# A change to a kernel

A Trainium2 kernel in raw Bass. Each change is traced through the code before it is run; then its result is given, and at the end why.

## The inputs

From the reference program:

~~~python
D_MODEL = 1024
BATCH = 1
SEQ = 1024
DEPTH = 2
GRID_W = 64
CTX_LEN = 256
N_EVEN = (DEPTH + 1) // 2
N_ODD = DEPTH // 2
EPS = 1e-6
ROPE_BASE = 10000.0
Q_BLOCK = 128
FFN_HIDDEN = ((8 * D_MODEL + 3 * 256 - 1) // (3 * 256)) * 256
HG_WIDTH = D_MODEL // 2
HG_HEAD_DIM = 128
HG_HEADS = HG_WIDTH // HG_HEAD_DIM
HG_CHUNK = 64
HY_WIDTH = D_MODEL - HG_WIDTH
HY_BANDS = 16
HY_EMB = 2 * HY_BANDS + 1
HY_FILTER_DIM = 64
HY_TARGET = 1e-2
HY_STEEP_PCT = 0.3
HY_GENTLE_PCT = 1.5
EVEN_IN = 5 * HG_WIDTH + 3 * HY_WIDTH
EVEN_OUT = HG_WIDTH + HY_WIDTH
DA_WIDTH = D_MODEL // 2
DA_HEAD_DIM = 64
DA_HEADS = DA_WIDTH // (2 * DA_HEAD_DIM)
DA_V_DIM = 2 * DA_HEAD_DIM
MLA_HEADS = 4
MLA_NOPE = 64
MLA_ROPE = 32
MLA_V = 128
MLA_Q_RANK = D_MODEL // 4
MLA_KV_RANK = D_MODEL // 8
ODD_IN = 3 * DA_WIDTH + MLA_Q_RANK + MLA_KV_RANK + MLA_ROPE
ODD_OUT = DA_HEADS * DA_V_DIM + MLA_HEADS * MLA_V
kernel_name = 'hybrid_hgrn2_hyena_diffattn_mla_dit'
~~~

The reference program's inputs, by name, type and shape:

~~~text
x: float32 [1, 1024, 1024]
c: float32 [1, 1024]
ctx: float32 [1, 256, 1024]
c_ctx: float32 [1024]
ada_w: float32 [2, 1024, 6144]
ada_b: float32 [2, 6144]
norm_mix_g: float32 [2, 1024]
norm_ffn_g: float32 [2, 1024]
ffn_w_gu: float32 [2, 1024, 5632]
ffn_w_down: float32 [2, 2816, 1024]
ev_w_in: float32 [1, 1024, 4096]
ev_w_out: float32 [1, 1024, 1024]
hg_lower_bound: float32 [1, 2, 512]
hg_out_norm_g: float32 [1, 128]
hy_short_w: float32 [1, 3, 1536]
hy_short_b: float32 [1, 1536]
hy_filt_w1: float32 [1, 33, 64]
hy_filt_b1: float32 [1, 64]
hy_filt_freq1: float32 [1, 64]
hy_filt_w2: float32 [1, 64, 64]
hy_filt_b2: float32 [1, 64]
hy_filt_freq2: float32 [1, 64]
hy_filt_w3: float32 [1, 64, 1024]
hy_skip: float32 [1, 512]
od_w_in: float32 [1, 1024, 1952]
od_w_out: float32 [1, 1024, 1024]
da_lambda: float32 [1, 4, 64]
da_subln_g: float32 [1, 128]
mla_q_norm_g: float32 [1, 256]
mla_w_uq: float32 [1, 256, 384]
mla_kv_norm_g: float32 [1, 128]
mla_w_ukv: float32 [1, 128, 768]
final_norm_g: float32 [1024]
~~~

## The kernel

This version passes the check below. Parts that the changes do not touch are left out, as marked.

~~~python
import math
from contextlib import ExitStack
import numpy as np
import concourse.bass as bass
from concourse import mybir
F32 = mybir.dt.float32
F32R = mybir.dt.float32r
ALU = mybir.AluOpType
ACT = mybir.ActivationFunctionType
AX = mybir.AxisListType
P = 128
D = 1024
KT = D // P
LAT, CTX = 1024, 256
TOK = LAT + CTX
NT = TOK // P
LT = LAT // P
# ... lines 18 to 26 left out
HW = 512
# ... lines 28 to 30 left out
LEVELS = 7
# ... lines 32 to 38 left out
V2_MIX, V2_FFN, V2_SW, V2_SB, V2_SKIP, V2_HG, V2_SUB, V2_QN, V2_KVN = 0, 16, 32, 68, 80, 84, 85, 86, 88
# ... lines 40 to 57 left out
def constants():
# ... lines 59 to 64 left out
    for L in (LAT, CTX):
        tt = np.linspace(0.0, 1.0, L, dtype=f)[:, None]
# ... lines 67 to 106 left out
    out["rope_da"] = np.ascontiguousarray(np.stack([np.tile(c, (2, 1)), np.tile(sn, (2, 1))], 1))
# ... lines 108 to 116 left out
class Steps:
    def __init__(self, eng, sem):
        self.eng, self.sem, self.base, self.k = eng, sem, 0, 0
    def done(self, ins):
        ins.then_inc(self.sem, 1)
        self.k += 1
    def settle(self):
        self.eng.wait_ge(self.sem, self.base + self.k)
    def link(self, ins):
        self.done(ins)
        self.settle()
    def enter(self, i, per):
        self.saved, self.per = self.base + self.k, per
        self.base, self.k = self.saved + i * per, 0
# ... lines 131 to 137 stand in the diff
            return ctx.enter_context(nc.semaphore(name))
        fence = ctx.enter_context(nc.sbuf_tensor("fence", [P, 212000 - 128], mybir.dt.uint8))
# ... lines 140 to 142 left out
        class Area:
            def __init__(self, at):
                self.at = at
            def __call__(self, name, shape, dt=F32):
                n = int(np.prod(shape[1:])) * size[dt]
                t = nc.alloc_sbuf_tensor_at(name, shape, dt, offset=self.at)
# ... lines 149 to 156 left out
        ident = keep("ident", [P, P])
        ones = keep("ones", [P, P])
        vc1 = keep("vc1", [P, V1_ROWS])
        vc2 = keep("vc2", [P, V2_ROWS])
# ... lines 161 to 164 left out
        lam = keep("lam", [P, 8])
# ... lines 166 to 171 left out
        ALL = ctx.enter_context(nc.psum_tensor("ALL", [P, 8 * 512], F32))
        PS = [ALL[:, b * 1536:(b + 1) * 1536] for b in range(2)]
        PM = ALL[:, 3072:4096]
# ... lines 175 to 182 left out
        def enter(eng, name):
            if BEFORE[name]:
                eng.wait_ge(phase_done, BEFORE[name])
# ... lines 186 to 192 stand in the diff
            "in0": slab_in(T["ev_w_in"][0]), "out0": slab_in(T["ev_w_out"][0]),
            "in1": slab_in(T["od_w_in"][0]), "out1": slab_in(T["od_w_out"][0]),
# ... lines 195 to 197 left out
        def sp_slab(sp, n, src, dst=None):
            b, use = n
            sp.wait_ge(w_ready[b], use)
            sp.dma_start(raw[b][:] if dst is None else dst(b), src).then_inc(raw_full[b], 16)
        def sp_linear(sp, name, src, slabs):
# ... lines 203 to 222 left out
        def pool_slab(pool, b, n, freed):
            pool.wait_ge(raw_full[b], 16 * (n + 1) if isinstance(n, int) else n * 16 + 16)
# ... lines 225 to 302 left out
        def norm_pairs(dve, name):
            z = NORMS.index(name)
            n = LAT if len(norm_chunks(name)) == 2 else TOK
            for p in range(NP):
# ... lines 307 to 309 left out
                dve.tensor_tensor(ntmp[p % 2][:, :n], square(2 * p)[:, :n], square(2 * p + 1)[:, :n], ALU.add).then_inc(s_pair, 1)
        def norm_act(act, st, name, split=True):
# ... lines 312 to 320 left out
            act.activation(nrs[:, :n], nrs[:, :n], ACT.Exp, scale=-0.5).then_inc(s_root, 1)
# ... lines 322 to 339 left out
        def norm_dve(dve, st, name):
# ... lines 341 to 345 left out
            def scale(k):
# ... lines 347 to 487 left out
        fspec = scratch["fspec"]
# ... lines 489 to 669 left out
        def in0_sp(sp):
            src = w_src["in0"]
# ... lines 672 to 699 left out
        def in0_dve(dve, st):
            enter(dve, "in0")
            with dve.Fori(0, A1) as i:
                st.enter(i, 4 * KT)
                for b in range(2):
                    dve.wait_ge(aw_full[b], i * 16 + (AW0 + 1) * 16)
                    dve.wait_ge(apart_used[b], i)
                    for k in range(KT):
                        for seg in range(2):
                            w, c, dst = aw1[b][:, k, :], csc[:, k, seg:seg + 1], apart[b][:, seg, :]
# ... lines 710 to 752 left out
        def mix_act(act, l, n):
            enter(act, f"mix{l}")
            with act.Fori(0, KT // 2) as i:
                for b in range(2):
                    act.wait_ge(m_full[b], 16 * (l * (KT // 2) + i + 1))
                    act.activation(AH[:, i * 2 + b, :n], mst[b][:, :n], ACT.Copy).then_inc(m_high[b], 1)
# ... lines 759 to 834 left out
        def ffn_act(act, l):
# ... lines 836 to 838 left out
            def up(g, par, u):
                for j in range(2):
# ... lines 841 to 845 left out
                    act.activation(HH[:, par * 2 + j, :n], hid[:, :n], ACT.Copy).then_inc(hh_there, 1)
# ... lines 847 to 853 left out
        def ffn_dve(dve, l):
# ... lines 855 to 867 left out
            def dn(u):
                for k in range(KT):
                    b = k % 2
                    dve.wait_ge(acc_full[b], u + k // 2 + 1)
                    gated_add(dve, PS[b], k, lambda seg: mod[:, l * 48 + 40 + k, seg:seg + 1], n).then_inc(acc_free[b], 1)
# ... lines 873 to 880 left out
                dve.wait_ge(acc_free[b], use + 6 * FG)
# ... lines 882 to 898 stand in the diff
        is_used = [sem(f"is_used{b}") for b in range(2)]
        spec_there = sem("spec_there")
# ... lines 901 to 919 stand in the diff
                sp.dma_start(fsl[b][:], fspec[LT + b]).then_inc(ds_full[b], 16)
            for n, (seg, th, kk) in enumerate(INV):
                b, use = n % 2, n // 2
                sp.wait_ge(spec_full[b], LT // 2 + 1) if use == 0 else sp.wait_ge(is_used[b], use)
# ... lines 924 to 964 stand in the diff
                dve.wait_ge(spec_full[b], use + 1)
                st.done(dve.tensor_tensor(ftmp[0][:], ur, fr, ALU.mult))
                st.done(dve.tensor_tensor(ftmp[1][:], ui, fi, ALU.mult))
                st.done(dve.tensor_tensor(ftmp[2][:], ur, fi, ALU.mult))
                st.link(dve.tensor_tensor(ftmp[3][:], ui, fr, ALU.mult))
                dve.sem_inc(spec_read[b], 1)
# ... lines 971 to 1029 stand in the diff
                pe.wait_ge(ds_full[b], use * 32 + 32)
                pe.wait_ge(spec_read[b], use)
                n = len(tts)
                for q in range(2):
                    for m, tt in enumerate(tts):
                        ins = pe.matmul(PS[b][:, q * 512:(q + 1) * 512], dslab[b][:, q, m, :], uTok[:, tt, :],
# ... lines 1036 to 1040 left out
            for b in range(CT):
                forward(b, LT // 2, range(LT, NT))
# ... lines 1043 to 1049 stand in the diff
                    pe.wait_ge(y_read, 1)
# ... lines 1051 to 1057 stand in the diff
                                        stop=(kk == count - 1 and q == 1), skip_group_check=True)
                st.link(ins) if kk == count - 1 else ins.then_inc(is_used[b], 1)
                if kk == count - 1:
                    pe.sem_inc(y_full, 1)
# ... lines 1062 to 1078 left out
        UPD = 3
# ... lines 1080 to 1084 left out
        GROUPS = [(d, list(zip(ORDER[d], ORDER[d][1:]))[g * UPD:(g + 1) * UPD])
                  for g in range((NT - 1) // UPD) for d in range(2)]
        NG = len(GROUPS)
# ... lines 1088 to 1100 left out
        def halves(ap, l):
            return ap.rearrange("p (n a h) -> p n a h", a=2, h=1 << l)
# ... lines 1103 to 1120 stand in the diff
            def load(dst, h, tile, full):
                sp.dma_start(dst, zT[of(h, 1, tile)]).then_inc(full, 16)
# ... lines 1123 to 1127 left out
            with sp.Fori(0, HEADS - 1) as i:
# ... lines 1129 to 1138 left out
                sp.dma_start(mixT[i], gtmp[:]).then_inc(mo_stored, 16)
            sp.wait_ge(mo_there, HEADS)
            sp.dma_start(mixT[HEADS - 1], gtmp[:]).then_inc(mo_stored, 16)
        def hgrn_act(act, st):
            enter(act, "hgrn")
            def turned(h, g):
                act.wait_ge(kd_turned, of(h, NG, g + 1))
                if g >= 2:
                    act.wait_ge(upd_full, of(h, NG, g - 1))
                act.activation(kdTok[g % 2][:].rearrange("p n c -> p (n c)"), KD_ACC, ACT.Copy).then_inc(kd_tok, 1)
            def start(h):
                act.wait_ge(gh_full, of(h, 32, 48))
                if h[1]:
                    act.wait_ge(gq_used, of(h, 1, 0))
                st.link(act.activation(gk[:], gz[:], ACT.Abs))
                st.link(act.activation(gk[:], gk[:], ACT.Exp, scale=-1.0))
                act.activation(gk[:], gk[:], ACT.Ln, bias=1.0).then_inc(softp, 1)
                act.wait_ge(log_there, of(h, 1, 1))
                act.activation(gk[:], gz[:], ACT.Exp, scale=-1.0).then_inc(k_there, 1)
                act.wait_ge(cum_there, of(h, 1, 1))
                st.done(act.activation(gdec[:, 0, :], gcum[:, 0, P - 1::P], ACT.Exp))
                st.done(act.activation(gdec[:, 1, :], gcum[:, 1, 0::P], ACT.Exp))
                st.settle()
            def body(h):
                for s in range(1, NS):
                    act.wait_ge(arg_there, of(h, NS, s if s == 1 else s + 1))
                    act.activation(garg[s % 2][:], garg[s % 2][:], ACT.Exp).then_inc(fac_there, 1)
                    if s == 1:
                        act.wait_ge(arg_there, of(h, NS, 2))
                        act.activation(glog[:], glog[:], ACT.Exp).then_inc(kdec_there, 1)
                        act.wait_ge(v_turned, of(h, 1, 1))
                        act.activation(vTok[:].rearrange("p n c -> p (n c)"), PS[1][:, 0:TOK], ACT.Copy).then_inc(v_tok, 1)
                    if s >= 3:
                        turned(h, s - 3)
                act.wait_ge(qk_there, of(h, NS, NS - 1))
                act.activation(garg[0][:], gcum[:], ACT.Exp).then_inc(qdec_there, 1)
                for g in range(NS - 3, NG):
                    turned(h, g)
                act.wait_ge(gg_full, of(h, 16, 16))
                act.activation(gg[:], gg[:], ACT.Silu).then_inc(gate_there, 1)
            def end(h):
                act.wait_ge(o_full, of(h, 1, 1))
                st.done(act.activation(gqe[0][:], PS[0][:, 0:TOK], ACT.Square))
                st.done(act.activation(gtmp[:], PS[0][:, 0:TOK], ACT.Copy))
                st.settle()
                act.sem_inc(osq_there, 1)
# ... lines 1185 to 1191 stand in the diff
            enter(pool, "hgrn")
            PER = 4 * LEVELS + 2
# ... lines 1194 to 1224 left out
        def hgrn_dve(dve, st):
# ... lines 1226 to 1231 left out
            def start(h):
                dve.wait_ge(softp, of(h, 1, 1))
                st.done(dve.scalar_tensor_tensor(glog[:], gz[:], 0.0, gk[:], ALU.min, ALU.subtract))
                st.link(dve.scalar_tensor_tensor(gz[:], gz[:], 0.0, gk[:], ALU.max, ALU.add))
                dve.sem_inc(log_there, 1)
                st.done(dve.tensor_tensor_scan(gcum[:, 0, :], keepm[:], glog[:, 0, :], 0.0, ALU.mult, ALU.add))
                st.link(dve.tensor_tensor_scan(gcum[:, 1, ::-1], keepm[:], glog[:, 1, ::-1], 0.0, ALU.mult, ALU.add))
                dve.sem_inc(cum_there, 1)
                dve.wait_ge(k_there, of(h, 1, 1))
                st.link(dve.tensor_tensor(gke[0][:], gk[:, 0, :], gk[:, 1, :], ALU.add))
                dve.sem_inc(qk_there, 1)
            def factors(h, s):
                l = s - 1
                dve.wait_ge(fac_there, of(h, LEVELS, s))
                if s >= 2:
                    dve.wait_ge(step_full, of(h, NS, s - 1))
# ... lines 1248 to 1254 left out
            def collect(h, s):
                mask = lmask[:, s, :].unsqueeze(1).broadcast_to([P, NT, P])
                dst = attn if s == 0 else gtmp
                dve.wait_ge(step_full, of(h, NS, s + 1))
                if s == 1:
                    dve.wait_ge(mo_stored, of(h, 16, 0))
# ... lines 1261 to 1265 left out
            def states(h, g):
                d, pairs = GROUPS[g]
                dve.wait_ge(upd_full, of(h, NG, g + 1))
# ... lines 1269 to 1272 left out
            def body(h):
                dve.wait_ge(gq_full, of(h, 16, 16))
                for s in range(1, NS):
                    factors(h, s)
                    if s == 1:
                        dve.wait_ge(kdec_there, of(h, 1, 1))
                        st.link(dve.tensor_tensor(glog[:], glog[:], gk[:], ALU.mult))
                        dve.sem_inc(kd_there, 1)
                    collect(h, s - 1)
                    if s >= 4:
                        states(h, s - 4)
                dve.wait_ge(qdec_there, of(h, 1, 1))
                for d in range(2):
                    st.done(dve.tensor_tensor(garg[0][:, d, :], garg[0][:, d, :], gq[:], ALU.mult))
                st.settle()
                dve.sem_inc(gq_used, 1)
                collect(h, NS - 1)
                for g in range(NS - 4, NG):
                    states(h, g)
                dve.sem_inc(state_there, 1)
            def end(h):
                dve.wait_ge(oroot, of(h, 1, 1))
                st.link(dve.tensor_tensor(gtmp[:], gtmp[:], groot[:], ALU.mult))
# ... lines 1296 to 1302 stand in the diff
            def step(h, s):
                pe.wait_ge(qk_there, of(h, NS, s + 1))
                if s == 1:
                    pe.wait_ge(v_tok, of(h, 1, 1))
                if s >= 2:
                    pe.wait_ge(step_read, of(h, NS, s - 1))
# ... lines 1309 to 1313 left out
            def turn(h, g):
                d, pairs = GROUPS[g]
                pe.wait_ge(kd_there, of(h, 1, 1))
                pe.wait_ge(kd_tok, of(h, NG, g))
# ... lines 1318 to 1320 left out
            def update(h, g):
                pe.wait_ge(kd_tok, of(h, NG, g + 1))
                pe.wait_ge(upd_read, of(h, NG, g))
# ... lines 1324 to 1355 left out
            pe.wait_ge(oss_full, HEADS)
            leave(pe)
        ta = Area(AREA)
        aq, ak, av = ta("aq", [P, TOK]), ta("ak", [P, TOK]), ta("av", [P, TOK])
        qr, kr = ta("qr", [P, LAT]), ta("kr", [P, TOK])
# ... lines 1361 to 1364 left out
        vtk = ta("vtk", [P, NT, P])
        od = ta("od", [P, LT, P])
        amo = ta("amo", [P, LAT])
        rope_da, rope_mla = ta("rope_da", [P, 2, LAT]), ta("rope_mla", [96, 2, LAT])
# ... lines 1369 to 1372 left out
        at_full, ah_full, ah_used = sem("at_full"), sem("ah_full"), sem("ah_used")
        rot_full, qk_rot, kctx_there = sem("rot_full"), sem("qk_rot"), sem("kctx_there")
        vt_full, vt_there = sem("vt_full"), sem("vt_there")
        s_full, s_max, p_done, pd_there, t_full, pt_ready, pv_full, o_read = (
            sem("s_full"), sem("s_max"), sem("p_done"), sem("pd_there"), sem("t_full"), sem("pt_ready"), sem("pv_full"), sem("o_read"))
        od_sq, od_root, od_there, od_turned, amo_stored = (
            sem("od_sq"), sem("od_root"), sem("od_there"), sem("od_turned"), sem("amo_stored"))
        lat_in, lat_sq, lat_ss, lat_root, kr_zero, kr_rot = (
            sem("lat_in"), sem("lat_sq"), sem("lat_ss"), sem("lat_root"), sem("kr_zero"), sem("kr_rot"))
        mq_full, mq_copied = sem("mq_full"), sem("mq_copied")
        N_TAB = 4
        DU, MU = 2 * LT, LT
        def attn_sp(sp):
            enter(sp, "attn")
            for k in range(2):
                sp.dma_start(cqn[:, k, :], zT[12 + k]).then_inc(lat_in, 16)
            sp.dma_start(ckvn[:], zT[14]).then_inc(lat_in, 16)
            for dst, name in ((rope_da, "rope_da"), (rope_mla, "rope_mla"), (rot_da, "rot_da"), (rot_mla, "rot_mla")):
                sp.dma_start(dst[:], T[name]).then_inc(at_full, 16)
            sp.wait_ge(kr_zero, 1)
            sp.dma_start(krr[64:96, :], zT[15][64:96, :]).then_inc(lat_in, 16)
            with sp.Fori(0, 4) as h:
                sp.wait_ge(qk_rot, h * 2)
                sp.wait_ge(kctx_there, h)
                sp.wait_ge(vt_full, h)
                sp.dma_start(aq[:], zT[h]).then_inc(ah_full, 16)
                sp.dma_start(ak[:], zT[h + 4]).then_inc(ah_full, 16)
# ... lines 1400 to 1406 stand in the diff
        OUT = slice(7 * 512, 7 * 512 + P)
        def tiles_pe(pe, sb, tb, J, parts):
            for i in range(LT + 2):
                if i < LT:
                    pe.wait_ge(p_done, sb + i * J)
                    for j in range(J):
                        lo, hi = parts[j]
                        chunks = FULL_CHUNKS if j == 0 else [(256, 512), (768, 512), (0, 256)]
                        for at, w in chunks:
                            if j and at == 0:
                                pe.wait_ge(s_max, sb + i * J + 1)
                            ins = pe.matmul(ALL[:, j * TOK + at:j * TOK + at + w], qr[lo:hi, i * P:(i + 1) * P],
                                            kr[lo:hi, at:at + w], start=True, stop=True, skip_group_check=True)
# ... lines 1420 to 1439 left out
        def tiles_act(act, sb, tb, J, scale):
            for i in range(LT + 1):
                for j in range(J):
                    if i < LT:
                        act.wait_ge(s_full, sb + (i + 1) * J)
                        act.wait_ge(s_max, sb + (i * J + j + 1))
                        act.wait_ge(pd_there, tb + i)
                        act.activation(prob[j][:], ALL[:, j * TOK:(j + 1) * TOK], ACT.Exp, bias=amax[:, 2 + j:3 + j],
                                       scale=scale, accum_out=rsum[:, i * J + j:i * J + j + 1]).then_inc(p_done, 1)
                if i >= 1:
                    t = i - 1
                    for m, (s0, n, col) in enumerate(TURN):
                        act.wait_ge(t_full, tb * 3 + (t * 3 + m + 1))
                        if t >= 2:
                            act.wait_ge(pv_full, tb + t - 1)
                        act.activation(probT[t % 2][:, s0 * P:(s0 + n) * P], ALL[:, col:col + n * P],
                                       ACT.Copy).then_inc(pt_ready, 1)
        def tiles_dve(dve, st, sb, tb, J, scale):
            for i in range(LT + 2):
                if 1 <= i <= LT:
# ... lines 1460 to 1466 left out
                    if J == 2:
                        st.done(ins)
                        c1 = slice(t * J + 1, t * J + 2)
# ... lines 1470 to 1472 left out
                if i < LT:
                    for j in range(J):
# ... lines 1475 to 1477 left out
                        dve.tensor_scalar(amax[:, 2 + j:3 + j], amax[:, j:j + 1], -scale, None, ALU.mult).then_inc(s_max, 1)
                if i >= 2:
                    t = i - 2
                    dve.wait_ge(pv_full, tb + t + 1)
                    dve.tensor_copy(od[:, t, :], ALL[:, OUT]).then_inc(o_read, 1)
            dve.wait_ge(o_read, tb + LT)
        def tile_steps(J):
            return LT * (1 + J) + (2 * LT if J == 2 else 0)
        def attn_pe(pe, st):
# ... lines 1487 to 1494 left out
            for at, w in LAT_CHUNKS:
# ... lines 1496 to 1521 stand in the diff
                ins.then_inc(mq_full, 1)
# ... lines 1523 to 1542 stand in the diff
            enter(act, "attn")
            for k, dst in enumerate((pd[0], pd[1], probT[0])):
                act.wait_ge(lat_in, 64)
                act.activation(dst[:], cqn[:, k, :] if k < 2 else ckvn[:], ACT.Square).then_inc(lat_sq, 1)
            act.wait_ge(lat_ss, 1)
            st.done(act.activation(prob[0][:], PS[0][:, 0:TOK], ACT.Ln, bias=eps_col[:, 0:1], scale=1.0 / 256))
            st.link(act.activation(prob[1][:], PS[1][:, 0:TOK], ACT.Ln, bias=eps_col[:, 0:1], scale=1.0 / 128))
            for b in range(2):
# ... lines 1551 to 1586 stand in the diff
            st.done(dve.tensor_tensor(arot[:acc.shape[0], 0:LAT], acc, tab[:, 1, :], ALU.mult))
            st.link(dve.tensor_tensor(dst, src, tab[:, 0, :], ALU.mult))
            return dve.tensor_tensor(dst, dst, arot[:acc.shape[0], 0:LAT], ALU.add)
        def attn_dve(dve, st):
# ... lines 1591 to 1595 left out
            for k in range(2):
                st.done(dve.scalar_tensor_tensor(cqn[:, k, :], cqn[:, k, :], vc2[:, V2_QN + k:V2_QN + k + 1], prob[0][:],
                                                 ALU.mult, ALU.mult))
            st.link(dve.scalar_tensor_tensor(ckvn[:], ckvn[:], vc2[:, V2_KVN:V2_KVN + 1], prob[1][:], ALU.mult, ALU.mult))
            dve.wait_ge(kr_rot, 1)
# ... lines 1601 to 1633 stand in the diff
        xo_there = [sem(f"xo_there{b}") for b in range(2)]
        out_stored = [sem(f"out_stored{b}") for b in range(2)]
        out_rows = out.rearrange("a (t p) d -> (a t) p d", p=P)
        def final_dve(dve, st):
# ... lines 1638 to 1640 left out
            with dve.Fori(0, LT // 2) as i:
                st.enter(i, 2)
                for b in range(2):
                    cols = bass.ds(i * (2 * P) + b * P, P)
# ... lines 1645 to 1659 left out
        def final_act(act, st):
            norm_act(act, st, "final", split=False)
            with act.Fori(0, LT // 2) as i:
                for b in range(2):
                    act.wait_ge(tile_turned[b], NT // 2 + i + 1)
                    act.wait_ge(out_stored[b], i * 16)
                    act.activation(xrow[b][:], PS[b][:, 0:D], ACT.Copy).then_inc(tile_read[b], 1)
# ... lines 1667 to 1761 left out
def kernel(**inputs):
# ... lines 1763 to 1774 left out
    scratch = {n: nc.dram_tensor(n + "_dram", s, _mybir.dt.float32, kind="Internal").ap() for n, s in SCRATCH.items()}
# ... lines 1776 to 1778 left out
~~~

## The check

Each version is built for the chip and then run in the instruction-level simulator with its race detector on. The run must end, and the outputs must be finite and agree with the reference within bounds. A version can fail by a data race, a semaphore race, a deadlock, NaN or inf, wrong values, a read of memory that it has not written, or a refusal by the build. The simulator fills memory that was never written with NaN and refuses most reads of bytes that still belong to an earlier tile. The race detector takes semaphore waits and drains, with what follows from them, as order. Queue order serves between TensorE's matmuls and transposes, except in the row-tile case below; on another engine it does not order a compute instruction's write after an earlier compute instruction's read, whatever the distance. It also counts as data races, when nothing orders them, two engines on one PSUM bank and 32-partition quadrant, reads included; two matmuls from different row tiles of one tiling mode into one bank and quadrant; and two Pool instructions in which different Q7 cores both read or both write the same 16 partitions, the cores being counted from each operand's start partition. A wait on an engine's compute instruction covers its earlier compute instructions. Most reads of SBUF or PSUM bytes last written under another tensor's name are refused, padding included.

## Change 1, to the kernel above

~~~diff
--- before.py
+++ after.py
@@ -131,7 +131,7 @@
     def leave(self, n):
         assert self.k == self.per, (self.k, self.per)
         self.base, self.k = self.saved + n * self.per, 0
-SCRATCH = {"fspec": (NT, P, 2, HW), "zT": (32, P, TOK), "mixT": (KT, P, TOK), "uT": (4, P, TOK + 4)}
+SCRATCH = {"fspec": (NT, P, 2, HW), "zT": (32, P, TOK), "mixT": (KT, P, TOK)}
 def build(nc, T, out, scratch):
     with ExitStack() as ctx:
         def sem(name):
@@ -186,7 +186,6 @@
         def leave(eng, last=None):
             eng.sem_inc(phase_done, 1)
         zT, mixT = scratch["zT"], scratch["mixT"]
-        uT_s = scratch["uT"]
         def slab_in(w, k_rows=D):
             return w.rearrange("(k p) n -> p k n", p=P)
         w_src = {
@@ -882,17 +881,16 @@
             leave(dve)
         PADW = TOK + 4
         ha = Area(AREA)
-        zp = [ha(f"zp{j}", [P, PADW]) for j in range(3)]
-        cv = [ha(f"cv{j}", [P, PADW]) for j in range(3)]
-        UTOK_AT = ha.at
+        Z = ha("Z", [P, 5, PADW])
+        U = ha("U", [P, 4, PADW])
         uTok = ha("uTok", [P, NT, HW])
         Y = ha("Y", [P, 2, NT, HW])
         dslab = [ha(f"dslab{b}", [P, 2, LT, P]) for b in range(2)]
         fsl = [ha(f"fsl{b}", [P, 2, HW]) for b in range(2)]
         ftmp = [ha(f"ftmp{j}", [P, HW]) for j in range(4)]
-        yT = nc.alloc_sbuf_tensor_at("yT", [P, 4, TOK], F32, offset=UTOK_AT)
-        hz_full, hz_used = sem("hz_full"), sem("hz_used")
-        u_there, u_turned, u_stored, utok_there = sem("u_there"), sem("u_turned"), sem("u_stored"), sem("utok_there")
+        hz_full = [sem(f"hz_full{b}") for b in range(2)]
+        hz_used = sem("hz_used")
+        u_there, u_turned, utok_there = sem("u_there"), sem("u_turned"), sem("utok_there")
         ds_full = [sem(f"ds_full{b}") for b in range(2)]
         spec_full = [sem(f"spec_full{b}") for b in range(2)]
         spec_read = [sem(f"spec_read{b}") for b in range(2)]
@@ -901,19 +899,27 @@
         y_full, y_read = sem("y_full"), sem("y_read")
         fo_there, fo_stored = sem("fo_there"), sem("fo_stored")
         SEGS = ((0, 1, LAT), (LAT, LAT + 3, CTX))
+        WINDOWS = ((512, 0, 1), (512, 512, 513), (CTX, LAT, LAT + 3))
         INV = [("lat", th, kk) for th in range(2) for kk in range(LT)] + [("ctx", 0, kk) for kk in range(CT)]
+        def result(n, c):
+            S, w = n % 2, WINDOWS[n][0]
+            return PS[S][:, c * 512:c * 512 + w] if c < 3 else PM[:, S * 512:S * 512 + w]
         def hyena_sp(sp):
             enter(sp, "hyena")
-            with sp.Fori(0, 4) as c:
-                sp.wait_ge(hz_used, c)
+            for c in range(4):
+                if c >= 2:
+                    sp.wait_ge(hz_used, c - 1)
                 for j, tile in ((0, 24), (1, 28)):
                     for t0, p0, w in SEGS:
-                        sp.dma_start(zp[j][:, p0:p0 + w], zT[c + tile][:, t0:t0 + w]).then_inc(hz_full, 16)
+                        sp.dma_start(Z[:, c % 2 * 2 + j, p0:p0 + w], zT[c + tile][:, t0:t0 + w]).then_inc(hz_full[c % 2], 16)
             with sp.Fori(0, LT // 2) as i:
                 for b in range(2):
                     sp.wait_ge(spec_read[b], i)
                     sp.dma_start(dslab[b][:].rearrange("p q k c -> p q (k c)"), T["dft_lat"][i * 2 + b]).then_inc(ds_full[b], 16)
                     sp.dma_start(fsl[b][:], fspec[i * 2 + b]).then_inc(ds_full[b], 16)
+                sp.wait_ge(hz_used, i + 4)
+                for t0, p0, w in SEGS:
+                    sp.dma_start(Z[:, 0, p0:p0 + w], zT[i + 20][:, t0:t0 + w]).then_inc(hz_full[0], 16)
             for b in range(CT):
                 sp.wait_ge(spec_read[b], LT // 2)
                 sp.dma_start(dslab[b][:, :, 0:CT, :].rearrange("p q k c -> p q (k c)"), T["dft_ctx"][b]).then_inc(ds_full[b], 16)
@@ -924,41 +930,32 @@
                 w = min(512, LAT if seg == "lat" else CTX)
                 flat = dslab[b][:].rearrange("p q k c -> p (q k c)")[:, 0:2 * w].rearrange("p (q w) -> p q w", q=2)
                 sp.dma_start(flat, T["inv_" + seg][th, kk]).then_inc(ds_full[b], 16)
-            sp.wait_ge(u_turned, 4)
-            sp.wait_ge(u_stored, 64)
-            with sp.Fori(0, 4) as c:
-                sp.wait_ge(hz_used, c + 4)
-                for t0, p0, w in SEGS:
-                    sp.dma_start(zp[2][:, p0:p0 + w], zT[c + 20][:, t0:t0 + w]).then_inc(hz_full, 16)
-                sp.dma_start(cv[2][:], uT_s[c]).then_inc(hz_full, 16)
-        def zero_pads(dve, st, bufs):
-            for t in bufs:
-                for c0, c1 in ((0, 1), (LAT + 1, LAT + 3), (PADW - 1, PADW)):
-                    st.done(dve.memset(t[:, c0:c1], 0.0))
+        def zero_pads(dve, st):
+            for c0, c1 in ((0, 1), (LAT + 1, LAT + 3), (PADW - 1, PADW)):
+                st.done(dve.memset(Z[:, 0:4, c0:c1], 0.0))
             st.settle()
         def short_conv(dve, st, dst, src, tile):
             inner = slice(1, PADW - 1)
             def col(tap):
-                return vc2[:, V2_SW + tap * 12 + tile:V2_SW + tap * 12 + tile + 1] if isinstance(tile, int) else \
-                    vc2[:, bass.ds(tile + (V2_SW + tap * 12), 1)]
+                return vc2[:, bass.ds(tile + (V2_SW + tap * 12), 1)]
             bias = vc2[:, bass.ds(tile + V2_SB, 1)]
             st.link(dve.tensor_scalar(dst[:, inner], src[:, inner], col(1), bias, ALU.mult, ALU.add))
             st.link(dve.scalar_tensor_tensor(dst[:, inner], src[:, 0:PADW - 2], col(0), dst[:, inner], ALU.mult, ALU.add))
             st.link(dve.scalar_tensor_tensor(dst[:, inner], src[:, 2:PADW], col(2), dst[:, inner], ALU.mult, ALU.add))
         def hyena_dve(dve, st):
             enter(dve, "hyena")
-            zero_pads(dve, st, zp + cv[2:])
-            with dve.Fori(0, 4) as c:
-                st.enter(c, 7)
-                dve.wait_ge(hz_full, c * 64 + 64)
-                short_conv(dve, st, cv[0], zp[0], c + 4)
-                short_conv(dve, st, cv[1], zp[1], c + 8)
-                dve.sem_inc(hz_used, 1)
-                dve.wait_ge(u_turned, c)
-                dve.wait_ge(u_stored, c * 16)
-                st.link(dve.tensor_tensor(cv[2][:, 1:PADW - 1], cv[0][:, 1:PADW - 1], cv[1][:, 1:PADW - 1], ALU.mult))
-                dve.sem_inc(u_there, 1)
-                st.leave(4)
+            zero_pads(dve, st)
+            with dve.Fori(0, 2) as i:
+                st.enter(i, 2 * 7)
+                for b in range(2):
+                    c = i * 2 + b
+                    dve.wait_ge(hz_full[b], i * 64 + 64)
+                    short_conv(dve, st, U[:, c, :], Z[:, b * 2, :], c + 4)
+                    short_conv(dve, st, Z[:, 4, :], Z[:, b * 2 + 1, :], c + 8)
+                    dve.sem_inc(hz_used, 1)
+                    st.link(dve.tensor_tensor(U[:, c, 1:PADW - 1], U[:, c, 1:PADW - 1], Z[:, 4, 1:PADW - 1], ALU.mult))
+                    dve.sem_inc(u_there, 1)
+                st.leave(2)
             def spectrum(b, use, kk):
                 ur, ui = PS[b][:, 0:512], PS[b][:, 512:1024]
                 fr, fi = fsl[b][:, 0, :], fsl[b][:, 1, :]
@@ -971,59 +968,45 @@
                 st.done(dve.tensor_tensor(Y[:, 0, kk, :], ftmp[0][:], ftmp[1][:], ALU.add))
                 st.link(dve.tensor_tensor(Y[:, 1, kk, :], ftmp[2][:], ftmp[3][:], ALU.subtract))
             with dve.Fori(0, LT // 2) as i:
-                st.enter(i, 12)
+                st.enter(i, 12 + 3)
                 for b in range(2):
                     spectrum(b, i, i * 2 + b)
+                dve.wait_ge(hz_full[0], i * 32 + (128 + 32))
+                short_conv(dve, st, Z[:, i + 1, :], Z[:, 0, :], i + 0)
+                dve.sem_inc(hz_used, 1)
                 st.leave(LT // 2)
             for b in range(CT):
                 spectrum(b, LT // 2, LT + b)
             dve.sem_inc(spec_there, 1)
-            dve.wait_ge(y_read, 3)
-            with dve.Fori(0, 4) as c:
-                st.enter(c, 7)
-                dve.wait_ge(hz_full, c * 48 + (4 * 64 + 48))
-                short_conv(dve, st, cv[0], zp[2], c)
-                for t0, p0, w in SEGS:
-                    st.done(dve.scalar_tensor_tensor(cv[2][:, p0:p0 + w], cv[2][:, p0:p0 + w], vc2[:, bass.ds(c + V2_SKIP, 1)],
-                                                     yT[:, c, t0:t0 + w], ALU.mult, ALU.add))
+            for n, (w, t0, p0) in enumerate(WINDOWS):
+                dve.wait_ge(y_full, n + 1)
+                for c in range(4):
+                    st.done(dve.scalar_tensor_tensor(U[:, c, p0:p0 + w], U[:, c, p0:p0 + w],
+                                                     vc2[:, V2_SKIP + c:V2_SKIP + c + 1], result(n, c), ALU.mult, ALU.add))
                 st.settle()
-                dve.wait_ge(fo_stored, c * 16)
-                for t0, p0, w in SEGS:
-                    st.done(dve.tensor_tensor(cv[1][:, t0:t0 + w], cv[2][:, p0:p0 + w], cv[0][:, p0:p0 + w], ALU.mult))
-                st.settle()
+                dve.sem_inc(y_read, 1)
+                st.link(dve.tensor_tensor(U[:, :, p0:p0 + w], U[:, :, p0:p0 + w], Z[:, 1:5, p0:p0 + w], ALU.mult))
                 dve.sem_inc(fo_there, 1)
-                dve.sem_inc(hz_used, 1)
-                st.leave(4)
             leave(dve)
         def hyena_act(act, st):
             enter(act, "hyena")
             with act.Fori(0, 4) as c:
-                act.wait_ge(u_there, c + 1)
-                act.dma_start(uT_s[c], cv[2][:]).then_inc(u_stored, 16)
                 act.wait_ge(u_turned, c + 1)
                 act.activation(uTok[:, :, bass.ds(c * P, P)], PS[0][:, 0:TOK].rearrange("p (t c) -> p t c", c=P),
                                ACT.Copy).then_inc(utok_there, 1)
-            for n, (w, t0) in enumerate(((512, 0), (512, 512), (CTX, LAT))):
-                act.wait_ge(y_full, n + 1)
-                S = n % 2
-                for c in range(4):
-                    src = PS[S][:, c * 512:c * 512 + w] if c < 3 else PM[:, S * 512:S * 512 + w]
-                    st.done(act.activation(yT[:, c, t0:t0 + w], src, ACT.Copy))
-                st.settle()
-                act.sem_inc(y_read, 1)
-            with act.Fori(0, 4) as c:
-                act.wait_ge(fo_there, c + 1)
-                act.dma_start(mixT[c + 4], cv[1][:, 0:TOK]).then_inc(fo_stored, 16)
-            act.wait_ge(fo_stored, 64)
+            for n, (w, t0, p0) in enumerate(WINDOWS):
+                act.wait_ge(fo_there, n + 1)
+                act.dma_start(mixT[4:8].rearrange("k p t -> p k t")[:, :, t0:t0 + w], U[:, :, p0:p0 + w]).then_inc(fo_stored, 16)
+            act.wait_ge(fo_stored, 16 * len(WINDOWS))
             leave(act)
         def hyena_pe(pe, st):
             enter(pe, "hyena")
-            with pe.Fori(0, 4) as c:
+            for c in range(4):
                 pe.wait_ge(u_there, c + 1)
                 pe.wait_ge(utok_there, c)
                 for tt in range(NT):
                     at = tt * P + (1 if tt < LT else 3)
-                    ins = pe.transpose(PS[0][:, tt * P:(tt + 1) * P], cv[2][:, at:at + P], ident[:])
+                    ins = pe.transpose(PS[0][:, tt * P:(tt + 1) * P], U[:, c, at:at + P], ident[:])
                 ins.then_inc(u_turned, 1)
             pe.wait_ge(utok_there, 4)
             def forward(b, use, tts):
@@ -1043,7 +1026,7 @@
             pe.wait_ge(spec_there, 1)
             for n, (seg, th, kk) in enumerate(INV):
                 b, use = n % 2, n // 2
-                S = th
+                window = th if seg == "lat" else 2
                 w = min(512, LAT if seg == "lat" else CTX)
                 count = LT if seg == "lat" else CT
                 if seg == "ctx" and kk == 0:
@@ -1051,7 +1034,7 @@
                 pe.wait_ge(ds_full[b], 32 * (LT // 2 + 1) + 16 * (use + 1))
                 flat = dslab[b][:].rearrange("p q k c -> p (q k c)")
                 for c in range(4):
-                    acc = PS[S][:, c * 512:c * 512 + w] if c < 3 else PM[:, S * 512:S * 512 + w]
+                    acc = result(window, c)
                     for q in range(2):
                         ins = pe.matmul(acc, Y[:, q, kk + (0 if seg == "lat" else LT), c * P:(c + 1) * P],
                                         flat[:, q * w:(q + 1) * w], start=(kk == 0 and q == 0),
@@ -1103,18 +1086,15 @@
         HEADS = 4
         def of(h, per, c):
             return h[0] * per + (h[1] * per + c)
-        def each_head(eng, st, start, body, end, steps):
-            start((0, 0))
+        def heads_in_turn(eng, st, body, seam, steps):
             with eng.Fori(0, HEADS - 1) as i:
                 if st:
                     st.enter(i, steps)
                 body((i, 0))
-                start((i, 1))
-                end((i, 0))
+                seam((i, 0), (i, 1))
                 if st:
                     st.leave(HEADS - 1)
             body((0, HEADS - 1))
-            end((0, HEADS - 1))
         def hgrn_sp(sp):
             enter(sp, "hgrn")
             sp.dma_start(lmask[:], T["levelmask"]).then_inc(gh_full, 16)
@@ -1185,7 +1165,12 @@
                 act.wait_ge(oss_full, of(h, 1, 1))
                 st.link(act.activation(groot[:], PS[1][:, 0:TOK], ACT.Ln, bias=eps_col[:, 0:1], scale=1.0 / P))
                 act.activation(groot[:], groot[:], ACT.Exp, scale=-0.5).then_inc(oroot, 1)
-            each_head(act, st, start, body, end, 7)
+            def seam(h, following):
+                start(following)
+                end(h)
+            start((0, 0))
+            heads_in_turn(act, st, body, seam, 7)
+            end((0, HEADS - 1))
             act.wait_ge(mo_stored, 16 * HEADS)
             leave(act)
         def hgrn_pool(pool):
@@ -1296,7 +1281,12 @@
                 dve.wait_ge(gate_there, of(h, 1, 1))
                 st.link(dve.scalar_tensor_tensor(gtmp[:], gtmp[:], vc2[:, V2_HG:V2_HG + 1], gg[:], ALU.mult, ALU.mult))
                 dve.sem_inc(mo_there, 1)
-            each_head(dve, st, start, body, end, 5 + 3 * LEVELS + 1 + 1 + 2 * LEVELS + 2 + NG * UPD + 2)
+            def seam(h, following):
+                start(following)
+                end(h)
+            start((0, 0))
+            heads_in_turn(dve, st, body, seam, 5 + 3 * LEVELS + 1 + 1 + 2 * LEVELS + 2 + NG * UPD + 2)
+            end((0, HEADS - 1))
             leave(dve)
         def hgrn_pe(pe, st):
             enter(pe, "hgrn")
@@ -1400,7 +1390,7 @@
                 sp.dma_start(av[:], zT[h + 8]).then_inc(ah_full, 16)
             uq = T["mla_w_uq"][0].rearrange("(k p) n -> p k n", p=P)
             with sp.Fori(0, 4) as h:
-                sp.wait_ge(ah_used, h + 4)
+                sp.wait_ge(vt_full, h + 4)
                 sp.dma_start(wuq[:], uq[:, :, bass.ds(h * 96, 96)]).then_inc(ah_full, 16)
                 sp.dma_start(wukv[:], T["mla_w_ukv"][0][:, bass.ds(h * 192, 192)]).then_inc(ah_full, 16)
         TURN = [(0, 4, 5 * 512), (4, 4, 6 * 512), (8, 2, 7 * 512 + P)]
@@ -1496,26 +1486,35 @@
                 ins = pe.matmul(PM[:96, at:at + w], rot_mla[:], krr[:, at:at + w], start=True, stop=True)
             ins.then_inc(kr_rot, 1)
             pe.wait_ge(lat_root, 1)
-            with pe.Fori(0, 4) as h:
-                pe.wait_ge(ah_used, h)
-                pe.wait_ge(ah_full, h * 48 + 48)
+            def rotation(h):
+                pe.wait_ge(ah_full, of(h, 48, 48))
                 for j, src in ((0, aq), (1, ak)):
                     for at, w in LAT_CHUNKS:
                         ins = pe.matmul(PS[j][:, at:at + w], rot_da[:], src[:, at:at + w], start=True, stop=True)
                     ins.then_inc(rot_full, 1)
-                pe.wait_ge(qk_rot, h * 2 + 2)
+            def values(h):
+                pe.wait_ge(qk_rot, of(h, 2, 2))
                 for s in range(NT):
                     ins = pe.transpose(PS[1][:, s * P:(s + 1) * P], av[:, s * P:(s + 1) * P], ident[:])
                 ins.then_inc(vt_full, 1)
-                pe.wait_ge(vt_there, h + 1)
-                tiles_pe(pe, h * DU, h * LT, 2, ((0, 64), (64, P)))
-                pe.wait_ge(od_there, h + 1)
+            def turn_result(h):
+                pe.wait_ge(od_there, of(h, 1, 1))
                 for tt in range(LT):
-                    ins = pe.transpose(PS[1][:, tt * P:(tt + 1) * P], od[:, tt, :], ident[:])
+                    ins = pe.transpose(PM[:, tt * P:(tt + 1) * P], od[:, tt, :], ident[:])
                 ins.then_inc(od_turned, 1)
-            with pe.Fori(0, 4) as h:
-                pe.wait_ge(ah_used, h + 4)
-                pe.wait_ge(ah_full, h * 32 + (4 * 48 + 32))
+            def body(h):
+                pe.wait_ge(vt_there, of(h, 1, 1))
+                pe.wait_ge(ah_used, of(h, 1, 0))
+                tiles_pe(pe, of(h, DU, 0), of(h, LT, 0), 2, ((0, 64), (64, P)))
+            def seam(h, following):
+                rotation(following)
+                turn_result(h)
+                values(following)
+            rotation((0, 0))
+            values((0, 0))
+            heads_in_turn(pe, None, body, seam, 0)
+            def latent_queries(h):
+                pe.wait_ge(ah_full, of(h, 32, 4 * 48 + 32))
                 for at, w in LAT_CHUNKS:
                     for k in range(2):
                         ins = pe.matmul(PS[0][:96, at:at + w], wuq[:, k, :], cqn[:, k, at:at + w], start=(k == 0), stop=(k == 1))
@@ -1523,20 +1522,26 @@
                 for at, w in FULL_CHUNKS:
                     ins = pe.matmul(PS[1][:64, at:at + w], wukv[:, 0:64], ckvn[:, at:at + w], start=True, stop=True)
                 ins.then_inc(mq_full, 1)
-                pe.wait_ge(mq_copied, h * 2 + 2)
+            def latent_rest(h):
+                pe.wait_ge(mq_copied, of(h, 2, 2))
                 for at, w in LAT_CHUNKS:
                     ins = pe.matmul(PS[0][:96, at:at + w], rot_mla[:], aq[:96, at:at + w], start=True, stop=True)
                 ins.then_inc(rot_full, 1)
                 for s in range(NT):
                     ins = pe.matmul(PS[1][:, s * P:(s + 1) * P], ckvn[:, s * P:(s + 1) * P], wukv[:, 64:192], start=True, stop=True)
                 ins.then_inc(vt_full, 1)
-                pe.wait_ge(qk_rot, h + 9)
-                pe.wait_ge(vt_there, h + 5)
-                tiles_pe(pe, h * MU + 4 * DU, h * LT + 4 * LT, 1, ((0, 96),))
-                pe.wait_ge(od_there, h + 5)
-                for tt in range(LT):
-                    ins = pe.transpose(PS[1][:, tt * P:(tt + 1) * P], od[:, tt, :], ident[:])
-                ins.then_inc(od_turned, 1)
+            def latent_body(h):
+                pe.wait_ge(qk_rot, of(h, 1, 9))
+                pe.wait_ge(vt_there, of(h, 1, 5))
+                pe.wait_ge(ah_used, of(h, 1, 4))
+                tiles_pe(pe, of(h, MU, 4 * DU), of(h, LT, 4 * LT), 1, ((0, 96),))
+            def latent_seam(h, following):
+                latent_queries(following)
+                turn_result((h[0], h[1] + HEADS))
+                latent_rest(following)
+            latent_seam((0, -1), (0, 0))
+            heads_in_turn(pe, None, latent_body, latent_seam, 0)
+            turn_result((0, 2 * HEADS - 1))
             pe.wait_ge(od_turned, 8)
             leave(pe)
         def attn_act(act, st):
@@ -1551,36 +1556,48 @@
                 st.done(act.activation(prob[b][:], prob[b][:], ACT.Exp, scale=-0.5))
             st.settle()
             act.sem_inc(lat_root, 1)
-            with act.Fori(0, 4) as h:
-                st.enter(h, 1)
-                act.wait_ge(ah_full, h * 48 + 48)
+            def context_keys(h):
+                act.wait_ge(ah_full, of(h, 48, 48))
                 act.activation(kr[:, LAT:], ak[:, LAT:], ACT.Copy).then_inc(kctx_there, 1)
-                act.wait_ge(vt_full, h + 1)
+            def values(h):
+                act.wait_ge(vt_full, of(h, 1, 1))
                 act.activation(vtk[:].rearrange("p n c -> p (n c)"), PS[1][:, 0:TOK], ACT.Copy).then_inc(vt_there, 1)
-                tiles_act(act, h * DU, h * LT, 2, 64 ** -0.5)
-                act.wait_ge(od_sq, h + 1)
+            def result(h, scale):
+                act.wait_ge(od_turned, of(h, 1, 1))
+                act.wait_ge(amo_stored, of(h, 16, 0))
+                st.link(act.activation(amo[:], PM, ACT.Copy, scale=scale))
+                act.sem_inc(ah_used, 1)
+                act.dma_start(mixT[of(h, 1, 0)][:, 0:LAT], amo[:]).then_inc(amo_stored, 16)
+            def subln(h):
+                act.wait_ge(od_sq, of(h, 1, 1))
                 act.activation(ass[:], ass[:], ACT.Sqrt, bias=eps_col[:, 0:1], scale=1.0 / P).then_inc(od_root, 1)
-                act.wait_ge(od_turned, h + 1)
-                act.wait_ge(amo_stored, h * 16)
-                st.link(act.activation(amo[:], PS[1][:, 0:LAT], ACT.Copy, scale=lam[:, 6:7]))
-                act.sem_inc(ah_used, 1)
-                act.dma_start(mixT[h][:, 0:LAT], amo[:]).then_inc(amo_stored, 16)
-                st.leave(4)
-            with act.Fori(0, 4) as h:
-                st.enter(h, 1)
-                act.wait_ge(mq_full, h * 2 + 1)
+            def body(h):
+                tiles_act(act, of(h, DU, 0), of(h, LT, 0), 2, 64 ** -0.5)
+            def seam(h, following):
+                context_keys(following)
+                subln(h)
+                result(h, lam[:, 6:7])
+                values(following)
+            context_keys((0, 0))
+            values((0, 0))
+            heads_in_turn(act, st, body, seam, 1)
+            def latent_queries(h):
+                act.wait_ge(mq_full, of(h, 2, 1))
                 act.activation(aq[:96, 0:LAT], PS[0][:96, 0:LAT], ACT.Copy).then_inc(mq_copied, 1)
-                act.wait_ge(mq_full, h * 2 + 2)
+                act.wait_ge(mq_full, of(h, 2, 2))
                 act.activation(kr[:64, :], PS[1][:64, 0:TOK], ACT.Copy).then_inc(mq_copied, 1)
-                act.wait_ge(vt_full, h + 5)
-                act.activation(vtk[:].rearrange("p n c -> p (n c)"), PS[1][:, 0:TOK], ACT.Copy).then_inc(vt_there, 1)
-                tiles_act(act, h * MU + 4 * DU, h * LT + 4 * LT, 1, 96 ** -0.5)
-                act.wait_ge(od_turned, h + 5)
-                act.wait_ge(amo_stored, h * 16 + 64)
-                st.link(act.activation(amo[:], PS[1][:, 0:LAT], ACT.Copy))
-                act.sem_inc(ah_used, 1)
-                act.dma_start(mixT[h + 4][:, 0:LAT], amo[:]).then_inc(amo_stored, 16)
-                st.leave(4)
+            def latent_body(h):
+                tiles_act(act, of(h, MU, 4 * DU), of(h, LT, 4 * LT), 1, 96 ** -0.5)
+            def latent_seam(h, following):
+                latent_queries(following)
+                result((h[0], h[1] + HEADS), 1.0)
+                values((following[0], following[1] + HEADS))
+            subln((0, HEADS - 1))
+            latent_queries((0, 0))
+            result((0, HEADS - 1), lam[:, 6:7])
+            values((0, HEADS))
+            heads_in_turn(act, st, latent_body, latent_seam, 1)
+            result((0, 2 * HEADS - 1), 1.0)
             act.wait_ge(amo_stored, 128)
             leave(act)
         def rotate(dve, st, dst, src, acc, tab):
@@ -1601,33 +1618,45 @@
             st.done(dve.tensor_tensor(arot[64:96, 0:LAT], PM[64:96, :], rope_mla[64:96, 1, :], ALU.mult))
             st.link(dve.tensor_tensor(krr[64:96, 0:LAT], krr[64:96, 0:LAT], rope_mla[64:96, 0, :], ALU.mult))
             st.link(dve.tensor_tensor(krr[64:96, 0:LAT], krr[64:96, 0:LAT], arot[64:96, 0:LAT], ALU.add))
-            with dve.Fori(0, 4) as h:
-                st.enter(h, 2 * 2 + tile_steps(2) + 4)
-                for j, (dst, src) in enumerate(((qr[:], aq), (kr[:, 0:LAT], ak))):
-                    dve.wait_ge(rot_full, h * 2 + j + 1)
-                    rotate(dve, st, dst, src[:, 0:LAT], PS[j][:, 0:LAT], rope_da).then_inc(qk_rot, 1)
-                    dve.wait_ge(qk_rot, h * 2 + j + 1)
-                dve.wait_ge(kctx_there, h + 1)
-                tiles_dve(dve, st, h * DU, h * LT, 2, 64 ** -0.5)
+            def rotation(h, j):
+                dst, src = ((qr[:], aq), (kr[:, 0:LAT], ak))[j]
+                dve.wait_ge(rot_full, of(h, 2, j + 1))
+                rotate(dve, st, dst, src[:, 0:LAT], PS[j][:, 0:LAT], rope_da).then_inc(qk_rot, 1)
+                dve.wait_ge(qk_rot, of(h, 2, j + 1))
+            def squares(h):
                 flat = od[:].rearrange("p t c -> p (t c)")
                 st.link(dve.tensor_tensor(arot[:, 0:LAT], flat, flat, ALU.mult))
                 st.link(dve.tensor_reduce(ass[:], arot[:, 0:LAT].rearrange("p (t c) -> p t c", c=P), AX.X, ALU.add))
                 dve.sem_inc(od_sq, 1)
-                dve.wait_ge(od_root, h + 1)
+            def subln(h):
+                dve.wait_ge(od_root, of(h, 1, 1))
                 st.link(dve.reciprocal(ass[:], ass[:]))
                 st.link(dve.tensor_tensor(od[:], od[:], ass[:].unsqueeze(2).broadcast_to([P, LT, P]), ALU.mult))
                 dve.sem_inc(od_there, 1)
-                st.leave(4)
-            with dve.Fori(0, 4) as h:
-                st.enter(h, 1 + 2 + tile_steps(1))
-                dve.wait_ge(mq_copied, h * 2 + 2)
+            def body(h):
+                dve.wait_ge(kctx_there, of(h, 1, 1))
+                tiles_dve(dve, st, of(h, DU, 0), of(h, LT, 0), 2, 64 ** -0.5)
+            def seam(h, following):
+                squares(h)
+                rotation(following, 0)
+                subln(h)
+                rotation(following, 1)
+            for j in range(2):
+                rotation((0, 0), j)
+            heads_in_turn(dve, st, body, seam, 2 * 2 + tile_steps(2) + 4)
+            squares((0, HEADS - 1))
+            subln((0, HEADS - 1))
+            def latent_rotation(h):
+                dve.wait_ge(mq_copied, of(h, 2, 2))
                 st.link(dve.tensor_copy(kr[64:96, :], krr[64:96, :]))
-                dve.wait_ge(rot_full, h + 9)
+                dve.wait_ge(rot_full, of(h, 1, 9))
                 rotate(dve, st, qr[:96, :], aq[:96, 0:LAT], PS[0][:96, 0:LAT], rope_mla).then_inc(qk_rot, 1)
-                dve.wait_ge(qk_rot, h + 9)
-                tiles_dve(dve, st, h * MU + 4 * DU, h * LT + 4 * LT, 1, 96 ** -0.5)
+                dve.wait_ge(qk_rot, of(h, 1, 9))
+            def latent_body(h):
+                tiles_dve(dve, st, of(h, MU, 4 * DU), of(h, LT, 4 * LT), 1, 96 ** -0.5)
                 dve.sem_inc(od_there, 1)
-                st.leave(4)
+            latent_rotation((0, 0))
+            heads_in_turn(dve, st, latent_body, lambda h, following: latent_rotation(following), 1 + 2 + tile_steps(1))
             leave(dve)
         xo = [nc.alloc_sbuf_tensor_at(f"xo{b}", [P, KT, P], F32, offset=AREA + b * 4096) for b in range(2)]
         xrow = [nc.alloc_sbuf_tensor_at(f"xrow{b}", [P, D], F32, offset=AREA + 8192 + b * 4096) for b in range(2)]
~~~

### Trace

1. The hunks in order.
- `SCRATCH` loses `uT`, and `uT_s` goes.
- Hyena buffers: `zp`, `cv`, `yT` become `Z [P,5,1284]` and `U [P,4,1284]`; `hz_full` becomes a pair; `u_stored` goes.
- `WINDOWS` and `result` name PSUM targets.
- Hyena SP, DVE, ACT, PE: loads alternate over `Z` slots, the x convolution moves into the spectrum loop, and DVE reads the inverse transform from PSUM.
- `each_head` becomes `heads_in_turn`, with a `seam`; hgrn ACT and DVE use it.
- Attention SP waits on `vt_full` for MLA weights.
- Attention PE, ACT, DVE overlap the next head's preparation with the previous head's result, now in `PM` (banks 6, 7).

2. Hyena input loads. Is a slot overwritten early? Head c=2 reuses slots 0 and 1 after `sp.wait_ge(hz_used, c - 1)`, value 1, posted after both settled convolutions of c=0; c=3 waits for 2. Each head makes 4 DMAs, so `hz_full[b]` reaches 64, then 128, matching `i * 64 + 64`. The x loads wait `i + 4`; 2 DMAs add 32, and DVE waits `i * 32 + (128 + 32)`: 160 first, 192, then 256 at i=3. Each group on a semaphore is issued only after DVE consumed the previous one, so no mixed counts arise.

3. Do the pads and destinations hold written data? `zero_pads` writes columns 0, 1025–1026, 1283 of slots 0–3; the DMAs write 1–1024 and 1027–1282, so they are disjoint. Every convolution source is slot 0–3. Destinations span 1–1282, and later reads of `U` and slot 4 stay there: the ctx window is 1027 to 1282. At i=0 the x convolution overwrites slot 1, last read by c=2 and settled; at i=3 it overwrites slot 4, the old temporary, settled too. Final `Z[:, 1:5]` therefore holds x for c=0–3.

4. Step counts. First loop: 3+3+1 per b, giving `2 * 7`. Spectrum loop: 6 per b plus 3, giving `12 + 3`. Both agree with `leave`.

5. Can the SP and DVE loops block each other? SP trip i loads slabs, then waits `hz_used >= i+4`; value 4 follows the first DVE loop, which needs no spectrum. DVE trip i reads two spectra, then waits for x; SP has issued both by then. Trip i+1 needs `spec_read` i+1 and `hz_used` i+5, both from DVE trip i. It closes.

6. The u path. PE waits `u_there` c+1 and transposes `U[:, c]`, which is not rewritten until `y_full`, after all PE forward work; the removed `u_turned` and `u_stored` waits guarded the single `cv[2]`, which is gone. `utok_there` still protects PS[0].

7. Inverse results. Window 0 uses banks 0–2 and 6, window 1 banks 3–5 and 7, window 2 the first set again. PE waits `y_read` 1 before ctx, and DVE posts it after `st.settle()` on window 0's four reads. `scalar_tensor_tensor` has one PSUM tensor and one SBUF tensor, which the Trainium skill's page on PSUM permits for VectorE. The product is linked before `fo_there`, and the three stores touch disjoint columns. ACT drains 48. Values are (u·skip+y)·x, as before.

8. Space. Padding aside, Hyena grows by 3·5136 = 15408 bytes to 46224+20480+40960+16384+8192+8192 = 140432. `AREA` is in lines left out, so the total cannot be formed.

9. hgrn. `start`, loop of body, `start`, `end`, then body and `end`: the same sequence and the same step totals.

10. Attention PSUM at the DA seam. After the last tile, `rotation(next)` writes banks 0, 1, 3, 4. Could ACT or DVE still read scores there? Transposing and multiplying the last probabilities needs them written by the ACT exponentials; the exact waits are in lines left out. `turn_result` writes banks 6 and 7 after `od_there`, which DVE posts after `wait_ge(o_read, tb + LT)`; PV itself needed the `probT` copies. ACT `result` reads `PM` and posts `ah_used`; PE `body` waits `of(h, 1, 0)`, so head 1 needs 1 and head 3 needs 3. `values(next)` writes banks 3–5 after `qk_rot` says DVE finished both rotations. Banks stay apart.

11. SBUF at that seam. `context_keys(next)` overwrites `kr[:, LAT:]` with only an `ah_full` wait: does PE still read it? `tiles_act` waited `s_full` for the last tile, so the score matmuls have ended. PE reads the new keys after `vt_there`, which follows the ACT copy. `vtk` is rewritten after `vt_full`, later in PE order than PV; the skill's TensorE page states that matmuls complete in program order. `od` is next written after the new head's `pv_full`, behind the transposes. `arot` is shared by `squares` and `rotate`, each settled.

12. Seam cycle. DVE: squares, rotation 0, subln, rotation 1. ACT: context keys, subln, result, values. PE: rotation, turn, values. SP's next loads need only `qk_rot`, `kctx_there`, `vt_full` from before the body. ACT subln needs `od_sq`, DVE subln needs `od_root`, PE turn needs `od_there`, PE values needs `qk_rot`, ACT values needs `vt_full`. No cycle. DVE steps 4+tile+4 and ACT's single link match.

13. MLA weights: is `vt_full` enough? For h=0 the wait is 4; for h≥1, `h + 4` is posted by the last matmul reading `wukv`, later than those reading `wuq`. `ah_full` is also awaited by ACT for 192. Count 4 needs DVE rotation of head 3, which follows subln(2), which follows ACT's `od_root`, issued after `context_keys` of head 3; so that wait precedes the new increments.

14. MLA handover. `latent_seam((0,-1),(0,0))` on PE: queries (`ah_full` 224), turn of head 3 (`od_there` 4), rest (`mq_copied` 2). ACT: subln, queries, `result` of head 3, values (`vt_full` 5). Body waits `qk_rot` 9, `vt_there` 5, `ah_used` 4. Later trips: `od_there` i+5, `vt_full` i+6, `amo_stored` 16i+64, `mixT[i+4]`. The last `turn_result((0, 7))` waits 8. `aq` is overwritten after `mq_full`, behind the earlier body's `qk_rot`. DVE steps 1+2+tile match. It closes.

15. Weighing. The riskiest new access is the PE rotation and query write into score banks while a head's result is still in hand; the score reads end with the exponentials that feed PV, and `pe.wait_ge(ah_used, of(h, 1, 0))` protects `PM` from the next tiles. Remaining doubt is the unseen space limit and possible overlays. A pass is forecast.

Verdict before the run: it passes the check (chance of passing: 83 in 100).

### Result

The version passed the check.

## Why change 1 passed

A near version failed with a semaphore race:

~~~text
SemaphoreRace: DVE (I-11587) waits for semaphore $170 hz_full >= 64, which can be met by SP (I-364) (incremented it to 16), SP (I-365) (incremented it to 32), SP (I-366) (incremented it to 48), SP (I-367) (incremented it to 64) and also by SP (I-368) (incremented it to 80), SP (I-369) (incremented it to 96), SP (I-370) (incremented it to 112), SP (I-371) (incremented it to 128): on hardware the wait may pass after either.
~~~

From that version to this one:

~~~diff
--- before.py
+++ after.py
@@ -889,5 +889,6 @@
         fsl = [ha(f"fsl{b}", [P, 2, HW]) for b in range(2)]
         ftmp = [ha(f"ftmp{j}", [P, HW]) for j in range(4)]
-        hz_full, hz_used = sem("hz_full"), sem("hz_used")
+        hz_full = [sem(f"hz_full{b}") for b in range(2)]
+        hz_used = sem("hz_used")
         u_there, u_turned, utok_there = sem("u_there"), sem("u_turned"), sem("utok_there")
         ds_full = [sem(f"ds_full{b}") for b in range(2)]
@@ -911,5 +912,5 @@
                 for j, tile in ((0, 24), (1, 28)):
                     for t0, p0, w in SEGS:
-                        sp.dma_start(Z[:, c % 2 * 2 + j, p0:p0 + w], zT[c + tile][:, t0:t0 + w]).then_inc(hz_full, 16)
+                        sp.dma_start(Z[:, c % 2 * 2 + j, p0:p0 + w], zT[c + tile][:, t0:t0 + w]).then_inc(hz_full[c % 2], 16)
             with sp.Fori(0, LT // 2) as i:
                 for b in range(2):
@@ -919,5 +920,5 @@
                 sp.wait_ge(hz_used, i + 4)
                 for t0, p0, w in SEGS:
-                    sp.dma_start(Z[:, 0, p0:p0 + w], zT[i + 20][:, t0:t0 + w]).then_inc(hz_full, 16)
+                    sp.dma_start(Z[:, 0, p0:p0 + w], zT[i + 20][:, t0:t0 + w]).then_inc(hz_full[0], 16)
             for b in range(CT):
                 sp.wait_ge(spec_read[b], LT // 2)
@@ -949,5 +950,5 @@
                 for b in range(2):
                     c = i * 2 + b
-                    dve.wait_ge(hz_full, i * 128 + (b * 64 + 64))
+                    dve.wait_ge(hz_full[b], i * 64 + 64)
                     short_conv(dve, st, U[:, c, :], Z[:, b * 2, :], c + 4)
                     short_conv(dve, st, Z[:, 4, :], Z[:, b * 2 + 1, :], c + 8)
@@ -971,5 +972,5 @@
                 for b in range(2):
                     spectrum(b, i, i * 2 + b)
-                dve.wait_ge(hz_full, i * 32 + (256 + 32))
+                dve.wait_ge(hz_full[0], i * 32 + (128 + 32))
                 short_conv(dve, st, Z[:, i + 1, :], Z[:, 0, :], i + 0)
                 dve.sem_inc(hz_used, 1)
~~~

The easiest place to break is the double-buffered hyena input. SP issues the loads of c=0 and c=1 with no wait between them, because `sp.wait_ge(hz_used, c - 1)` runs only for `c >= 2`.

`hz_full = [sem(f"hz_full{b}") for b in range(2)]`, with `.then_inc(hz_full[c % 2], 16)`, gives each slot pair its own count. DVE's `dve.wait_ge(hz_full[b], i * 64 + 64)` can then be met only by the four DMAs of that head. The next group on the same semaphore, c=2, is issued after `hz_used` 1, which DVE posts once its wait for 64 has passed and both convolutions are settled.

The near version kept one `hz_full`. Its message lists I-364 to I-367 (16 to 64), likely the c=0 loads, and I-368 to I-371 (80 to 128), likely the c=1 loads, all able to meet DVE's `hz_full >= 64`. Engine completions of the second group could fill the count before the first had landed, so slots 0 and 1 could be read stale. That could also harm a chip run (not run).

The message names the fault, and the Trainium skill's DMA page gives the rule against it: one semaphore per in-flight slot, not one per stream.

The trace in hindsight. The forecast was right. Step 2 decided it: "Each group on a semaphore is issued only after DVE consumed the previous one". Recounted, `hz_full[0]` reaches 64 for c=0 and 128 for c=2, and `hz_full[1]` the same for c=1 and c=3. The step did not say that c=0 and c=1 are in flight together, which is why the pair is needed.

Recounting also confirms 140432 bytes, padding aside, in step 8, the 7 and 15 steps in step 4, and 224, 9, 5 and 4 in step 14. Steps 8 and 10 rested partly on left-out lines (`AREA` and the waits inside the tiles). The result settles both doubts, space and score-bank reuse, for the build and the simulator.

To carry over. When a change lets loads for two buffer slots be in flight at once and the consumer waits for one slot's loads before the other's, check that each slot's DMAs count on their own semaphore and that the next group on that semaphore is issued only after the consumer's wait for the previous group has passed, or after that group's own increments.
